# A change to a kernel

A Trainium2 kernel in raw Bass. Each change is traced through the code before it is run; then its result is given, and at the end why.

## The inputs

From the reference program:

~~~python
D_MODEL = 2048
BATCH = 1
SEQ = 512
DEPTH = 1
DEC_BATCH = 8
DEC_SEQ = 1
PAST_LEN = 2048
PAGE_SIZE = 128
MIX_DIM = D_MODEL
CONV_DIM = MIX_DIM // 4
CONV_W = 3
HG_DIM = MIX_DIM // 4
HG_HEADS = 4
HG_DK = HG_DIM // HG_HEADS
HG_CHUNK = 16
HEAD_DIM = 64
ATTN_DIM = MIX_DIM - CONV_DIM - HG_DIM
N_HEADS = ATTN_DIM // HEAD_DIM
N_KV_HEADS = N_HEADS // 4
Q_PER_KV = N_HEADS // N_KV_HEADS
KV_DIM = N_KV_HEADS * HEAD_DIM
WINDOW = 128
N_GROUPS = 4
EXPERTS_PER_GROUP = 4
N_EXPERTS = N_GROUPS * EXPERTS_PER_GROUP
TOP_K = 2
D_EXPERT = D_MODEL // 4
ALPHA = (2 * DEPTH) ** 0.25
BETA = (8 * DEPTH) ** -0.25
LN_EPS = 1e-5
RMS_EPS = 1e-6
SPLIT_SIZES = (CONV_DIM, CONV_DIM, CONV_DIM, HG_DIM, HG_DIM, HG_DIM, HG_DIM, ATTN_DIM, KV_DIM, KV_DIM)
IN_DIM = sum(SPLIT_SIZES)
kernel_name = "hymba_hybrid_conv_hgrn2_swa_hmoe_step"
F32 = jnp.float32
_drawn_inputs = setup_inputs
def setup_inputs(seed: int = 0) -> dict:
    key = jax.random.key(seed)
    ks = jax.random.split(key, 24)
    nrm = lambda k, shape, scale: jax.random.normal(k, shape, F32) * scale
    w_buf = min(WINDOW, PAST_LEN)
    return {
        "x_prompt": nrm(ks[0], (BATCH, SEQ, D_MODEL), 1.0),
        "x_sample": nrm(ks[1], (DEC_BATCH, DEC_SEQ, D_MODEL), 1.0),
        "state_conv": nrm(ks[2], (DEPTH, DEC_BATCH, CONV_W - 1, CONV_DIM), 1.0),
        "state_hgrn": nrm(ks[3], (DEPTH, DEC_BATCH, HG_HEADS, HG_DK, HG_DK), 0.5),
        "cache_k_win": nrm(ks[4], (DEPTH, DEC_BATCH, w_buf, N_KV_HEADS, HEAD_DIM), 1.0),
        "cache_v_win": nrm(ks[5], (DEPTH, DEC_BATCH, w_buf, N_KV_HEADS, HEAD_DIM), 1.0),
        "w_in": nrm(ks[6], (DEPTH, D_MODEL, IN_DIM), D_MODEL ** -0.5),
        "w_out": nrm(ks[7], (DEPTH, MIX_DIM, D_MODEL), BETA * MIX_DIM ** -0.5),
        "conv_w": nrm(ks[8], (DEPTH, CONV_W, CONV_DIM), CONV_W ** -0.5),
        "hg_lb_param": nrm(ks[9], (DEPTH, HG_DIM), 1.0),
        "hg_gain": 1.0 + nrm(ks[10], (DEPTH, HG_DK), 0.02),
        "attn_sinks": nrm(ks[11], (DEPTH, N_HEADS), 1.0),
        "ln1_g": 1.0 + nrm(ks[12], (DEPTH, D_MODEL), 0.02),
        "ln1_b": nrm(ks[13], (DEPTH, D_MODEL), 0.02),
        "w_group": nrm(ks[14], (DEPTH, D_MODEL, N_GROUPS), D_MODEL ** -0.5),
        "b_group": nrm(ks[15], (DEPTH, N_GROUPS), 0.01),
        "w_router": nrm(ks[16], (DEPTH, D_MODEL, N_EXPERTS), D_MODEL ** -0.5),
        "b_router": nrm(ks[17], (DEPTH, N_EXPERTS), 0.01),
        "w_gate": nrm(ks[18], (DEPTH, N_EXPERTS, D_MODEL, D_EXPERT), D_MODEL ** -0.5),
        "w_up": nrm(ks[19], (DEPTH, N_EXPERTS, D_MODEL, D_EXPERT), D_MODEL ** -0.5),
        "w_down": nrm(ks[20], (DEPTH, N_EXPERTS, D_EXPERT, D_MODEL), BETA * D_EXPERT ** -0.5),
        "ln2_g": 1.0 + nrm(ks[21], (DEPTH, D_MODEL), 0.02),
        "ln2_b": nrm(ks[22], (DEPTH, D_MODEL), 0.02),
    }
def setup_inputs(seed=0):
    import zlib
    import numpy as np
    out = dict(_drawn_inputs(seed))
    spreads = {}
    factors = {'hg_gain': 21.57,
     'b_group': 168.698,
     'b_router': 27.406,
     'ln2_g': 20.894,
     'ln2_b': 21.545,
     'attn_sinks': 9.04}
    for name, (base, spread) in spreads.items():
        noise = np.random.default_rng([zlib.crc32(name.encode()), seed]).standard_normal(out[name].shape)
        drawn = base * np.exp(spread * noise) if base else spread * noise
        out[name] = __import__('jax').numpy.asarray(drawn.astype(out[name].dtype))
    for name, factor in factors.items():
        out[name] = (out[name] * factor).astype(out[name].dtype)
    return out
~~~

## The kernel

This version passes the check below. Parts that the changes do not touch are left out, as marked.

~~~python
import math
from contextlib import ExitStack
import numpy as np
import concourse.bass as bass
from concourse import mybir
F32 = mybir.dt.float32
F32R = mybir.dt.float32r
F16 = mybir.dt.float16
I32 = mybir.dt.int32
ALU = mybir.AluOpType
ACT = mybir.ActivationFunctionType
AX = mybir.AxisListType
D = 2048
SEQ, DB = 512, 8
T = SEQ + DB
HALF = T // 2
NT, TT = 5, T // 5
KC = D // 128
NU = 40
# ... lines 20 to 33 left out
def feature_order():
    cc, ch, cb = 512, 1024, 0
    hq, hf, hi, hg = 1536, 2048, 2560, 3072
# ... lines 37 to 42 left out
    for h in range(4):
        out += [np.arange(b + 128 * h, b + 128 * h + 128) for b in (hq, hf, hi, hg)]
# ... lines 45 to 55 left out
NQ = 4 * NU
STEPS = [(l, qb) for l in range(2) for qb in range(4)]
def schedule():
    at = {q: [] for q in range(NQ + 40)}
    for t in range(2):
        b = (24, 56)[t]
        at[b].append(("att_setup", t))
        for i in range(8):
            at[b + 1 + 3 * i].append(("att_scores", 8 * t + i))
            at[b + 4 + 3 * i].append(("att_turn", 8 * t + i))
# ... lines 66 to 81 left out
def build(nc, a, o):
# ... lines 83 to 88 left out
    IDENT = sb("IDENT", [128, 128], F32, 0)
    ONES = sb("ONES", [128, 128], F32, 512)
    NDIST = sb("NDIST", [128, 256], F32, 1024)
    MASK = sb("MASK", [128, 8, 128], F16, 2048)
    NDS = sb("NDS", [64, 2, 128], F32, 4096)
    SM = sb("SM", [128, 512], F32, 5120)
    O_RING = 7168
    RAW = sb("RAW", [128, 2, 2048], F32, O_RING)
    HI = sb("HI", [128, 2, 2048], F32R, O_RING + 16384)
    LO = sb("LO", [128, 2, 2048], F32R, O_RING + 32768)
# ... lines 99 to 101 left out
    O_Y = O_XT + 66560
    Y = sb("Y", [128, KC, T], F32, O_Y)
    O_PR = O_Y + 33280
    PR = sb("PR", [128, 16, T], F32, O_PR)
    O_T = O_PR + 33280
# ... lines 107 to 109 left out
    KCA = sb("KCA", [128, DB, 128], F32, O_T + 10240)
    VCA = sb("VCA", [128, DB, 128], F32, O_T + 14336)
    SELF = sb("SELF", [DB, 2, 128], F32, O_T + 18432)
# ... lines 113 to 169 left out
    HIST = SM[:, 64:128].rearrange("p (j b r) -> p j b r", j=4, b=DB)
    MX = SM[:, 128:144].rearrange("p (k j) -> p k j", j=4)
    MXS = SM[:, 144:150]
    DEC = SM[:, 152:156]
    FS = [SM[:, 160:168], SM[:, 168:176]]
    ST = SM[:, 192:312].rearrange("p (i n s) -> p i n s", i=NT, n=4)
    MV = SM[:, 320:340].rearrange("p (i s) -> p i s", i=NT)
    with ExitStack() as ctx:
        def sem(name):
            return ctx.enter_context(nc.semaphore(name))
        s_const = sem("const_in")
        s_ones = sem("ones_set")
        s_x = [sem(f"x_in{g}") for g in range(8)]
        s_xh = sem("x_hi")
        s_xl = sem("x_lo")
# ... lines 185 to 190 stand in the diff
        s_grp = sem("group_done")
        s_act = sem("act_chain")
        s_dve = sem("dve_chain")
        s_vt_t = sem("v_turned")
        s_vt = sem("v_copied")
        s_sc = sem("scores_ready")
        s_mx = sem("max_ready")
        s_ex = sem("exp_ready")
        s_p = sem("probs_ready")
        s_tp = sem("probs_turned")
        s_pt = sem("probs_t_copied")
        s_pv = sem("pv_ready")
        s_yc = sem("pv_copied")
        s_kc = sem("cache_in")
        s_self = sem("self_rows_in")
        s_w_kv = sem("kv_states_out")
# ... lines 207 to 325 left out
        EBF = small("EBF", [TT, 32])
        EBI = small("EBI", [1, 32], I32)
        def used(eng, u):
            if u < NU:
                eng.wait_ge(s_acc, 2 * u + 2)
            else:
                eng.wait_ge(s_ob, 2 * (u - NU) + 2)
        block = ctx.enter_context(nc.Block())
        def acc(m):
            return BANK[:, m % 3, 0:HALF]
        MB = [BANK[:, 3 + k, :] for k in range(5)]
        def slot(u):
            return PR[:, u % 16, :]
        def passed(eng):
            eng.sem_inc(s_passed, 1)
# ... lines 341 to 356 stand in the diff
            vc = a["cache_v"].rearrange("b s n -> s b n")
# ... lines 358 to 378 stand in the diff
                    sp.wait_ge(h_o, h)
                sp.dma_start(S0[:, :, :], a["s0"][h]).then_inc(h_s0, 16)
            def hg3(h):
                sp.wait_ge(h_st, h + 1)
# ... lines 383 to 403 stand in the diff
            for k in range(2):
                unit(NU + k, a["w_out"][k])
            sp.wait_ge(s_grp, 10)
            sp.wait_ge(h_out, 128)
            sp.dma_start(o["cs"], CVO[:, :, :]).then_inc(c_out, 16)
            sp.wait_ge(c_out, 16)
            def residual(m):
                if m < NRT:
                    sp.wait_ge(s_yl, m + 1)
                else:
                    sp.wait_ge(s_log, (m - NRT) // 4 + 1)
                sp.dma_start(RT[:, m % NRT, :], a["xT"][:, T * m:T * m + T]).then_inc(s_r[m % NRT], 16)
            for m in range(4):
                residual(m)
            def bload(i, m0, w, j):
# ... lines 419 to 421 left out
                        sp.wait_ge(b_lo[(i - NRAW) % NHL], (i - NRAW) // NHL + 1)
                else:
                    sp.wait_ge(b_lo[(2 + i) % NHL], (2 + i) // NHL + 1 + 4 * (j - 1))
                    passed(sp)
                sp.dma_start(RAWB[:, s, :], w).then_inc(b_raw[s], 16)
            for n in range(KC):
                if n + 2 < KC:
                    unit(NU + n + 2, a["w_out"][n + 2])
                if n + 4 < KC:
                    residual(n + 4)
                if n == 0:
                    sp.wait_ge(s_yl, KC)
                    sp.dma_start(WR[:, :, :], a["wr"]).then_inc(s_wr, 16)
                    sp.dma_start(GB1[:, :, :], a["gb1"]).then_inc(s_wr, 16)
                    sp.dma_start(LG[:, :], a["ln1g"]).then_inc(s_lg, 16)
# ... lines 437 to 443 stand in the diff
                bload(i, None, (a["w_gate"], a["w_up"])[i % 2][0, :, 2048 * (i // 2):2048 * (i // 2) + 2048], 0)
            for i in range(NT):
                if i >= NT - NXD:
                    sp.wait_ge(s_x1d, i - NT + NXD + 1)
                else:
                    sp.wait_ge(s_x1, i + 1)
                sp.dma_start(x1_rows[i * TT:(i + 1) * TT, :], R[:, i, :]).then_inc(s_x1w, 16)
            sp.wait_ge(b_yw, 16)
            for i in range(NRAW, 8):
                bload(i, None, (a["w_gate"], a["w_up"])[i % 2][0, :, 2048 * (i // 2):2048 * (i // 2) + 2048], 0)
            sp.wait_ge(r_idx, 1)
            nb = sp.value_load(EBI[0:1, 31:32], min_val=8, max_val=MAXB - 1) + 1
            def gate_up(j, m0):
                e = sp.value_load(EBI[0:1, bass.ds(j, 1)], min_val=0, max_val=NE - 1)
                for i in range(8):
# ... lines 459 to 479 left out
            sp.wait_ge(b_xg, 16 * nb)
            passed(sp)
            sp.wait_ge(b_xl, 4 * nb + 4)
            passed(sp)
            sp.wait_ge(b_yw, 16 * nb + 16)
            passed(sp)
            for i in range(NT):
                for c, dst in ((0, YA), (1, YB)):
                    sp.dma_start(dst[:, i, :], y_rows[c * T + i * TT:c * T + (i + 1) * TT, :]).then_inc(f_in[i], 16)
            for i in (0, 1, 2, 4, 3):
                if i in (2, 3):
                    sp.wait_ge(f_y, i - 1)
                else:
                    sp.wait_ge(f_yd, 3 if i == 4 else i + 1)
                n = TT if i < NT - 1 else TT - DB
# ... lines 495 to 501 stand in the diff
        def _(pool):
            def lo(u):
# ... lines 504 to 513 stand in the diff
            pool.memset(XG[:, :], 0.0).then_inc(s_ones, 1)
            pool.wait_ge(s_lg, 32)
            for i in range(NT - NXD):
                pool.wait_ge(s_nrm, i + 1)
                pool.tensor_tensor(R[:, i, :], R[:, i, :], LG[:, :], ALU.mult).then_inc(s_x1g, 1)
                pool.wait_ge(s_x1g, i + 1)
                pool.tensor_tensor(R[:, i, :], R[:, i, :], LB[:, :], ALU.add).then_inc(s_x1, 1)
            pool.wait_ge(s_ones, 2)
            last_token, last_row = pool.to_reg(T - 1), pool.to_reg(2 * T - 1)
            def gather(j, landed):
                pool.tensor_copy(TIXC[:, :], TIX[:, bass.ds(j, 1)]).then_inc(b_ix, 1)
                pool.wait_ge(b_ix, j + 1)
                passed(pool)
                pool.indirect_dma_start(
                    out=XG[:, :], out_offset=None, in_=x1_rows,
                    in_offset=bass.IndirectOffsetOnAxis(ap=TIXC[:, 0:1], axis=0),
# ... lines 530 to 553 left out
            scatter(nb)
            pool.wait_ge(b_xg, 16 * nb)
            passed(pool)
            for i in range(2, NT):
                pool.wait_ge(f_in[i], 32)
                pool.tensor_tensor(YA[:, i, :], YA[:, i, :], YB[:, i, :], ALU.add).then_inc(f_ab, 1)
            pool.wait_ge(f_ln, 32)
            for i in (2, 3):
                pool.wait_ge(f_g, i + 1)
                pool.tensor_tensor(R[:, i, :], R[:, i, :], LB2[:, :], ALU.add).then_inc(f_y, 1)
        @block.scalar
        def _(act):
            chain = [0]
            def done(ins):
                chain[0] += 1
# ... lines 569 to 575 stand in the diff
            def copy_proj(m):
                u, hf = m // 2, m % 2
                act.wait_ge(s_acc, m + 1)
                if u >= 16 and hf == 0:
# ... lines 580 to 586 stand in the diff
                if u in HG0:
                    scale = DK ** -0.5
                act.activation(PR[:, u % 16, hf * HALF:(hf + 1) * HALF], acc(m), ACT.Copy, scale=scale).then_inc(s_pr, 1)
# ... lines 590 to 596 stand in the diff
            def att_scores(s):
                l, qb = STEPS[s % 8]
                k0 = 128 if qb == 0 else 0
                act.wait_ge(s_mx, s + 1)
                for j in range(4):
                    ins = act.activation(SC[:, j, k0:256], SC[:, j, k0:256], ACT.Exp, bias=MX[:, 1, j:j + 1],
                                         accum_out=MX[:, 3, j:j + 1])
                done(ins)
                act.activation(MX[:, 2, :], MX[:, 2, :], ACT.Exp).then_inc(s_ex, 1)
            def att_turn(s):
                l, qb = STEPS[s % 8]
                h0 = 1 if qb == 0 else 0
                act.wait_ge(s_tp, s + 1)
                if s >= 1:
                    act.wait_ge(s_pv, s)
                for k in range(h0, 2):
                    ins = act.activation(PT[:, k, :, :], MB[2 + k].rearrange("p (c n) -> p c n", c=4), ACT.Copy)
                ins.then_inc(s_pt, 1)
            def smp(s, t):
                if s == 0:
                    act.wait_ge(s_m[0], t + 1)
                    for k in range(2):
                        ins = act.activation(KTS[:, 4 * k:4 * k + 4, :], MB[2 + k].rearrange("p (c n) -> p c n", c=4), ACT.Copy)
                    ins.then_inc(s_m[1], 1)
                elif s == 1:
                    act.wait_ge(s_m[2], t + 1)
                    act.activation(SST[:, 0:32], MB[0][:, 0:32], ACT.Copy)
                    act.activation(SST[:, 32:64], MB[1][:, 0:32], ACT.Copy).then_inc(s_m[3], 1)
# ... lines 625 to 628 left out
                elif s == 3:
                    act.wait_ge(s_m[8], t + 1)
                    act.activation(PST[:, :], MB[3][:, 0:64], ACT.Copy).then_inc(s_m[9], 1)
# ... lines 632 to 655 left out
                act.activation(e[:, :, 0, :], runs(SF[:, :], n)[:, :, 0, :], ACT.Exp).then_inc(h_fac, 1)
            def hg_final(h):
                act.wait_ge(h_vt, h + 1)
                act.activation(VTK[:, :, :], MB[2].rearrange("p (c n) -> p c n", c=4), ACT.Copy).then_inc(h_vtc, 1)
                act.wait_ge(h_acc, 8 * h + 8)
                act.activation(EF[:, 0, 0:SEQ], PF[:, :], ACT.Exp)
                act.activation(EF[:, 1, 0:SEQ], SF[:, :], ACT.Exp).then_inc(h_fin, 1)
            def hg(s, h):
                if s == 1:
                    act.wait_ge(h_kt, h + 1)
                    act.activation(PF[:, :], MB[2], ACT.Copy).then_inc(h_ktc, 1)
                elif s == 3:
                    act.wait_ge(h_gc, h + 1)
                    act.activation(EF[:, 1, :], EF[:, 1, :], ACT.Exp, scale=-1.0).then_inc(h_ge, 1)
                elif s == 5:
# ... lines 671 to 678 stand in the diff
                if q % 2 == 0 and q >= 2:
                    copy_proj(q // 2 - 1)
                if q % 4 == 0 and q // 4 + 1 < NU:
                    hi(q // 4 + 1)
                for what, n in MIX[q]:
                    if what == "att_setup":
                        att_setup(n)
                    elif what == "att_scores":
                        att_scores(n)
                    elif what == "att_turn":
                        att_turn(n)
                    elif what.startswith("smp"):
                        smp(int(what[3:]), n)
                    elif what == "hg_prep":
                        hg_prep(n)
                    elif what == "hg_factor":
                        hg_factor(n)
                    elif what == "hg_final":
                        hg_final(n)
                    elif what in ("hg1", "hg3", "hg5"):
                        hg(int(what[2:]), n)
            hi(NU)
            copy_proj(2 * NU - 1)
            act.wait_ge(s_acc, 2 * NU)
            for c in range(KC):
                if c in (8, 12):
                    act.wait_ge(s_grp, 8 if c == 8 else 10)
                act.activation(XH[:, c, :], Y[:, c, :], ACT.Copy).then_inc(s_yh, 1)
            act.wait_ge(h_out, 128)
            def residual_copies(k):
                act.wait_ge(s_turn, 4 * k + 4)
                for i in range(NT):
                    act.activation(R[:, i, 512 * k:512 * k + 512], BANK[0:TT, 2 + i, :], ACT.Copy).then_inc(s_rcp, 1)
            for n in range(KC):
                if n + 1 < KC:
                    hi(NU + n + 1)
# ... lines 715 to 731 left out
            def bhi(i, m0, j):
# ... lines 733 to 740 left out
                act.activation(HIB[:, s, :], RAWB[:, r, :], ACT.Copy).then_inc(b_hi, 1)
# ... lines 742 to 748 left out
            def token_hi(g, j):
                act.wait_ge(b_tx, 4 * j + g + 1)
                act.activation(XGH[:, 4 * g:4 * g + 4, :], BANK[:, 2 + g % 2, :].rearrange("p (c n) -> p c n", c=4), ACT.Copy).then_inc(b_xh, 1)
            def h_hi(j):
                act.wait_ge(b_th, j + 1)
                act.activation(HTH[:, :, :], BANK[:, 6, :].rearrange("p (c n) -> p c n", c=4), ACT.Copy).then_inc(b_hh, 1)
            def out_copy(n, i, j):
                act.wait_ge(b_used, 12 * j - 3 + i)
                act.activation(YO[:, 512 * n:512 * n + 512], BANK[:, 4 + n % 2, :], ACT.Copy).then_inc(b_y, 1)
# ... lines 758 to 790 left out
            bhi(3, 0, nb)
            for n in range(1, 4):
                out_copy(n, n, nb)
            for i in range(NT):
                act.wait_ge(f_st, i + 1)
                done(act.activation(YA[:, i, :], R[:, i, :], ACT.Square, bias=MV[0:TT, i, 0:1], accum_out=MV[0:TT, i, 1:2]))
                act.activation(MV[0:TT, i, 2:3], MV[0:TT, i, 1:2], ACT.Sqrt, bias=EPS_LN[0:TT, :], scale=1.0 / D).then_inc(f_sd, 1)
                act.wait_ge(f_rs, i + 1)
                act.activation(R[:, i, :], R[:, i, :], ACT.Identity, scale=MV[0:TT, i, 2:3], bias=MV[0:TT, i, 3:4]).then_inc(f_nm, 1)
        @block.vector
        def _(dve):
            chain = [0]
            def done(ins):
                chain[0] += 1
                ins.then_inc(s_dve, 1)
# ... lines 806 to 812 stand in the diff
            done(dve.tensor_tensor(LBT, LBP, LBP, ALU.subtract))
            done(dve.tensor_scalar(LBT, LBT, 1.0, None, ALU.add))
            done(dve.reciprocal(OML, LBT))
            done(dve.tensor_tensor(LBT, LBT, OML, ALU.mult))
            done(dve.tensor_tensor(LB0, LBT, LBT, ALU.subtract))
            done(dve.tensor_scalar(OML, LB0, -1.0, 1.0, ALU.mult, ALU.add))
            def att_scores(s):
                t, (l, qb) = s // 8, STEPS[s % 8]
                k0 = 128 if qb == 0 else 0
                dve.wait_ge(s_sc, s + 1)
                if s >= 1:
                    dve.wait_ge(s_tp, s)
                for j in range(4):
                    h = 8 * t + 4 * l + j
                    src = MB[j // 2].rearrange("p (c n) -> p c n", c=2)[:, j % 2, k0:256]
                    ins = dve.scalar_tensor_tensor(SC[:, j, k0:256], NDIST[:, k0:256], SLOPE[h], src, ALU.mult, ALU.add)
# ... lines 829 to 833 left out
                dve.tensor_tensor(MX[:, 2, :], sk, MX[:, 0, :], ALU.subtract).then_inc(s_mx, 1)
# ... lines 835 to 840 left out
            def att_pv(s):
# ... lines 842 to 844 left out
                dve.tensor_copy(Y[b:b + 64, 4 * t:4 * t + 4, 128 * qb:128 * qb + 128],
                                MB[4][b:b + 64, :].rearrange("p (c n) -> p c n", c=4)).then_inc(s_yc, 1)
            def smp(s, t):
                if s == 2:
                    dve.wait_ge(s_m[4], t + 1)
                    done(dve.tensor_tensor(SSR[:, :], MB[1][0:64, 0:128], NDS[:, t, :], ALU.add))
                    done(dve.tensor_reduce(MXS[0:64, 0:1], SSR[:, :], AX.X, ALU.max))
                    sk = SINKC[0:64, t:t + 1]
                    done(dve.tensor_tensor(MXS[0:64, 0:1], MXS[0:64, 0:1], sk, ALU.max))
                    dve.tensor_scalar(MXS[0:64, 1:2], MXS[0:64, 0:1], -1.0, None, ALU.mult)
                    dve.tensor_tensor(MXS[0:64, 2:3], sk, MXS[0:64, 0:1], ALU.subtract).then_inc(s_m[5], 1)
                    dve.wait_ge(s_m[6], t + 1)
                    done(dve.tensor_tensor(MXS[0:64, 3:4], MXS[0:64, 3:4], MXS[0:64, 2:3], ALU.add))
                    done(dve.reciprocal(MXS[0:64, 3:4], MXS[0:64, 3:4]))
                    dve.tensor_scalar(SSR[:, :], SSR[:, :], MXS[0:64, 3:4], None, ALU.mult).then_inc(s_m[7], 1)
                elif s == 4:
                    dve.wait_ge(s_m[10], t + 1)
                    dve.tensor_copy(Y[:, 4 * t:4 * t + 4, SEQ:T],
                                    MB[4][:, 0:32].rearrange("p (b g) -> p g b", b=DB)).then_inc(s_grp, 1)
            def hg_prep(h):
                q0 = HG0[h]
# ... lines 866 to 872 stand in the diff
                done(dve.reciprocal(f, f))
                done(dve.tensor_scalar(f, f, OML[:, h:h + 1], LB0[:, h:h + 1], ALU.mult, ALU.add))
                dve.tensor_copy(FS[h % 2], f[:, SEQ:T]).then_inc(h_f, 1)
            def hg_k(h):
                f = slot(HG0[h] + 1)
                if h:
                    dve.wait_ge(h_out, 32 * h)
                done(dve.memset(SF[:, :], 0.0))
                dve.wait_ge(h_g, h + 1)
                dve.tensor_scalar(f, f, -1.0, 1.0, ALU.mult, ALU.add).then_inc(h_k, 1)
            def runs(tile, n):
                return tile.rearrange("p (b s n) -> p b s n", s=2, n=n)
            def hg_factor(x):
                h, l = x // 8, x % 8
                q, k = slot(HG0[h]), slot(HG0[h] + 1)
# ... lines 888 to 902 left out
            def hg_level(x):
                h, l = x // 8, x % 8
                dve.wait_ge(h_lev, 8 * h + l + 1)
                if l == 0:
                    m = MASK[:, l:l + 1, :].to_broadcast([128, 4, 128])
                    dve.tensor_tensor(AT[:, :, :], MB[0].rearrange("p (c n) -> p c n", c=4), m, ALU.mult).then_inc(h_acc, 1)
                else:
                    n = 1 << (l - 1)
                    m = runs(MASK[:, l, :], n)[:, :, 1, :].unsqueeze(1).to_broadcast([128, 4, 64 // n, n])
# ... lines 912 to 915 left out
            def hg(s, h):
# ... lines 917 to 955 left out
                elif s == 5:
# ... lines 957 to 959 left out
                    dve.tensor_tensor(Y[:, 8 + h, :], TMP[:, :], g, ALU.mult).then_inc(s_grp, 1)
            def conv(j):
                cc, ch, cb = (slot(CV0[j] + k) for k in range(3))
                dve.wait_ge(s_pr, 2 * CV0[j] + 6)
                y = Y[:, 12 + j, :]
# ... lines 965 to 976 left out
            for q in range(NQ):
                for what, n in MIX[q]:
                    if what == "att_scores":
                        att_scores(n)
                    elif what == "att_pv":
                        att_pv(n)
                    elif what.startswith("smp"):
                        smp(int(what[3:]), n)
                    elif what == "hg_prep":
                        hg_prep(n)
                    elif what == "hg_k":
                        hg_k(n)
                    elif what == "hg_factor":
                        hg_factor(n)
                    elif what == "hg_level":
                        hg_level(n)
                    elif what in ("hg0", "hg1", "hg2", "hg3", "hg4", "hg5"):
                        hg(int(what[2:]), n)
                    elif what == "conv":
                        conv(n)
            for c in range(KC):
# ... lines 998 to 1000 left out
                dve.tensor_tensor(XL[:, c, :], Y[:, c, :], XH[:, c, :].bitcast(F32), ALU.subtract).then_inc(s_yl, 1)
# ... lines 1002 to 1035 left out
            done(tt(LO_G[:, :, :], LO_G[:, :, :], T20[:, :, :], ALU.subtract))
# ... lines 1037 to 1044 left out
            tt(G4[1][:, :, :], gl, bc(col(GM), TT, NT, 4), ALU.subtract).then_inc(r_e, 1)
# ... lines 1046 to 1052 left out
            done(ts(G4[2][:, :, :], G4[0][:, :, :], 0.5, -NEG, ALU.subtract, ALU.mult))
# ... lines 1054 to 1063 left out
            tt(DIF[:, :], V2[:, :], V1[:, :], ALU.subtract).then_inc(r_e, 1)
# ... lines 1065 to 1081 left out
            tt(ONE[:, :, :], GE[:, :, 0:MAXB + 1], GE[:, :, 1:MAXB + 2], ALU.subtract)
# ... lines 1083 to 1112 left out
            def blo(i, m0, j):
                s, r = (i % NHL, i % NRAW) if m0 is None else ((2 + i) % NHL, (2 + i) % NRAW)
                dve.wait_ge(b_hi, i + 1 if m0 is None else 12 * j + i - 3)
                dve.tensor_tensor(LOB[:, s, :], RAWB[:, r, :], HIB[:, s, :].bitcast(F32), ALU.subtract).then_inc(b_lo[s], 1)
# ... lines 1117 to 1121 left out
            def token_lo(g, j):
                dve.wait_ge(b_xh, 4 * j + g + 1)
                dve.tensor_tensor(XGL[:, 4 * g:4 * g + 4, :], BANK[:, 2 + g % 2, :].rearrange("p (c n) -> p c n", c=4),
                                  XGH[:, 4 * g:4 * g + 4, :].bitcast(F32), ALU.subtract).then_inc(b_xl, 1)
            def h_lo(j):
                dve.wait_ge(b_hh, j + 1)
                dve.tensor_tensor(HTL[:, :, :], BANK[:, 6, :].rearrange("p (c n) -> p c n", c=4), HTH[:, :, :].bitcast(F32),
                                  ALU.subtract).then_inc(b_hl, 1)
# ... lines 1130 to 1192 left out
            rstd(3)
            gained(2)
            gained(3)
            rstd(4)
            gained(4)
            shifted(4)
        @block.tensor
        def _(pe):
            def products(bank, hw, lw, hf, c, ready):
                cols = slice(hf * HALF, (hf + 1) * HALF)
                pe.matmul(bank, hw[:, c, :], XH[:, c, cols], start=(c == 0), stop=False)
                pe.matmul(bank, hw[:, c, :], XL[:, c, cols], start=False, stop=False)
                ins = pe.matmul(bank, lw[:, c, :], XH[:, c, cols], start=False, stop=(c == KC - 1))
                if c == KC - 1:
                    ins.then_inc(ready, 1)
# ... lines 1208 to 1217 stand in the diff
                        products(acc(hf), hw, lw, hf, c, s_acc)
            def quarter(u, hf, kq):
# ... lines 1220 to 1226 stand in the diff
                lw = LO[:, u % 2, :].rearrange("p (c n) -> p c n", c=KC)
                for c in range(8 * kq, 8 * kq + 8):
                    products(acc(m), hw, lw, hf, c, s_acc)
            def att_setup(t):
                u0 = ATT0[t]
                pe.wait_ge(s_pr, 2 * u0 + 12)
                pe.wait_ge(s_const, 160)
                if t:
                    pe.wait_ge(s_grp, t)
                for c in range(4):
                    ins = pe.transpose(MB[2][:, 128 * c:128 * c + 128], slot(u0 + 1)[:, 128 * c:128 * c + 128], IDENT[:, :])
                ins.then_inc(s_vt_t, 1)
                for k in range(2):
                    ins = pe.transpose(MB[3][0:DB, 128 * k:128 * k + 128], slot(u0 + k)[:, SEQ:T], IDENT[:, :])
                ins.then_inc(s_vt_t, 1)
            def att_scores(s):
# ... lines 1243 to 1247 left out
                for j in range(4):
                    dst = MB[j // 2].rearrange("p (c n) -> p c n", c=2)[:, j % 2, k0:256]
                    ins = pe.matmul(dst, slot(u0 + 2 + j)[b:b + 64, 128 * qb:128 * qb + 128],
                                    slot(u0)[b:b + 64, 128 * qb - 128 + k0:128 * qb + 128], start=True, stop=True)
                ins.then_inc(s_sc, 1)
            def att_turn(s):
# ... lines 1254 to 1258 left out
                for k in range(1 if qb == 0 else 0, 2):
                    for j in range(4):
                        ins = pe.transpose(MB[2 + k][:, 128 * j:128 * j + 128], SC[:, j, 128 * k:128 * k + 128], IDENT[:, :])
                ins.then_inc(s_tp, 1)
            def att_pv(s):
# ... lines 1264 to 1268 left out
                ks = [1] if qb == 0 else [0, 1]
                for k in ks:
                    ins = pe.matmul(MB[4][b:b + 64, :], VT[:, qb - 1 + k, b:b + 64], PT[:, k, :, :],
                                    start=(k == ks[0]), stop=(k == 1))
                ins.then_inc(s_pv, 1)
            def smp(s, t):
                u0 = ATT0[t]
                if s == 0:
                    pe.wait_ge(s_kc, 32 * (t + 1))
                    pe.wait_ge(s_self, 32 * (t + 1))
                    pe.wait_ge(s_pt, 8 * t + 8)
                    for b in range(DB):
                        ins = pe.transpose(MB[2 + b // 4][:, 128 * (b % 4):128 * (b % 4) + 128], KCA[:, b, :], IDENT[:, :])
# ... lines 1282 to 1291 left out
                elif s == 2:
                    pe.wait_ge(s_m[3], t + 1)
                    pe.transpose(MB[1][0:64, 0:128], SST[:, :], IDENT[:, :]).then_inc(s_m[4], 1)
                elif s == 3:
                    pe.wait_ge(s_m[7], t + 1)
                    pe.transpose(MB[3][:, 0:64], SSR[:, :], IDENT[0:64, 0:64]).then_inc(s_m[8], 1)
                elif s == 4:
                    pe.wait_ge(s_m[9], t + 1)
                    pe.wait_ge(s_yc, 8 * t + 8)
                    for b in range(DB):
                        for l in range(2):
                            c = 32 * l + 4 * b
                            ins = pe.matmul(MB[4][64 * l:64 * l + 64, 4 * b:4 * b + 4], VCA[:, b, 64 * l:64 * l + 64],
                                            PST[:, c:c + 4], start=True, stop=True)
                    ins.then_inc(s_m[10], 1)
            def hg_level(x):
# ... lines 1308 to 1316 left out
                for c in range(4):
                    cols = slice(128 * c, 128 * c + 128)
                    if l == 0:
                        ins = pe.matmul(MB[0][:, cols], k[:, cols], q[:, cols], start=True, stop=True)
                    else:
                        n = 1 << (l - 1)
                        qq = QF[:, z, cols].rearrange("p (b s n) -> p b s n", s=2, n=n)[:, :, 1, :]
                        ins = pe.matmul(MB[l % 2][:, 64 * c:64 * c + 64], QF[:, z, cols], qq, start=True, stop=True)
                ins.then_inc(h_lev, 1)
                if l == 4:
                    v = slot(HG0[h] + 2)
                    for c in range(4):
                        ins = pe.transpose(MB[2][:, 128 * c:128 * c + 128], v[:, 128 * c:128 * c + 128], IDENT[:, :])
                    ins.then_inc(h_vt, 1)
            def spread(h, c):
# ... lines 1332 to 1334 left out
                for b in range(4):
                    t = SEQ + 4 * c + b
                    ins = pe.transpose(MB[4][:, 128 * b:128 * b + 128], v[:, t:t + 1].to_broadcast([128, 128]), IDENT[:, :])
                ins.then_inc(h_vb, 1)
            def hg(s, h):
# ... lines 1340 to 1342 left out
                elif s == 1:
                    pe.wait_ge(h_ks, h + 1)
                    pe.wait_ge(h_vtc, h + 1)
                    for c in range(4):
                        ins = pe.transpose(MB[2][:, 128 * c:128 * c + 128], EF[:, 1, 128 * c:128 * c + 128], IDENT[:, :])
# ... lines 1348 to 1354 left out
                elif s == 4:
# ... lines 1356 to 1358 left out
                    for c in range(4):
                        cols = slice(128 * c, 128 * c + 128)
                        pe.matmul(MB[0][:, cols], VTK[:, c, :], AT[:, c, :], start=True, stop=(c == 0))
                        if c:
                            pe.matmul(MB[0][:, cols], SF[:, 128 * c - 128:128 * c], QF[:, 0, cols], start=False, stop=True)
# ... lines 1364 to 1371 left out
            for q in range(NQ):
# ... lines 1373 to 1376 left out
                for what, n in MIX[q]:
                    if what == "att_setup":
                        att_setup(n)
                    elif what == "att_scores":
                        att_scores(n)
                    elif what == "att_turn":
                        att_turn(n)
                    elif what == "att_pv":
                        att_pv(n)
                    elif what.startswith("smp"):
                        smp(int(what[3:]), n)
                    elif what == "hg_level":
                        hg_level(n)
                    elif what in ("hg0", "hg1", "hg2", "hg4", "hg5"):
                        hg(int(what[2:]), n)
            def turn(n):
# ... lines 1393 to 1396 left out
                    pe.wait_ge(s_rcp, NT * (n // 4))
                for i in range(NT):
                    ins = pe.transpose(BANK[0:TT, 2 + i, 128 * (n % 4):128 * (n % 4) + 128], RT[:, n % NRT, i * TT:(i + 1) * TT], IDENT[:, :])
                ins.then_inc(s_turn, 1)
            def router(k):
                if k == 0:
                    pe.wait_ge(s_gw, 1)
                    for j, w in ((400, GW), (420, WR)):
                        for c in range(KC):
                            pe.matmul(BANK[0:TT, 7, j:j + 20], ONES[:, 0:TT], w[:, c, :], start=(c == 0), stop=(c == KC - 1))
                for i in range(NT):
                    for c in range(4):
                        ins = pe.matmul(BANK[0:TT, 7, 100 * k + 20 * i:100 * k + 20 * i + 20], RT[:, (4 * k + c) % NRT, i * TT:(i + 1) * TT],
                                        GW[:, 4 * k + c, :], start=(c == 0), stop=(c == 3))
                ins.then_inc(s_log, 1)
# ... lines 1412 to 1418 stand in the diff
                lw = LO[:, u % 2, :].rearrange("p (c n) -> p c n", c=KC)
                if n == 0:
                    for c in range(KC):
                        pe.wait_ge(s_yl, c + 1)
                        for hf in range(2):
                            products(BANK[:, hf, 0:HALF], hw, lw, hf, c, s_ob)
                    continue
                for hf in range(2):
                    pe.wait_ge(s_rt, 2 * n + hf - 1)
                    for c in range(KC):
                        products(BANK[:, hf, 0:HALF], hw, lw, hf, c, s_ob)
                    if hf == 0 and n >= 1:
                        turn(n - 1)
                        if n % 4 == 0:
                            router(n // 4 - 1)
# ... lines 1434 to 1452 left out
            def tokens(g, j):
# ... lines 1454 to 1457 left out
                for c in range(4):
                    ins = pe.transpose(BANK[:, 2 + g % 2, 128 * c:128 * c + 128], XG[:, 4 * g + c:D:KC], IDENT[:, :])
# ... lines 1460 to 1477 left out
            def turn_h(j):
# ... lines 1479 to 1481 left out
                for c in range(4):
                    ins = pe.transpose(BANK[:, 6, 128 * c:128 * c + 128], H[:, c:512:4], IDENT[:, :])
# ... lines 1484 to 1510 left out
def kernel(x_prompt, x_sample, state_conv, state_hgrn, cache_k_win, cache_v_win,
           w_in, w_out, conv_w, hg_lb_param, hg_gain, attn_sinks, ln1_g, ln1_b,
# ... lines 1513 to 1517 left out
    arrays = {
        "xT": x.reshape(T, KC, 128).transpose(2, 1, 0).reshape(128, KC * T),
        "w_in": A(w_in)[0][:, feature_order()].reshape(KC, 128, NU, 128).transpose(2, 1, 0, 3).reshape(NU, 128, 2048),
# ... lines 1521 to 1550 left out
    arrays |= {
        "ident": np.eye(128, dtype=f),
        "ndist": np.where((dist >= 0) & (dist < WIN), -dist, NEG).astype(f),
        "mask": np.stack(levels, axis=1).astype(np.float16),
        "nds": (-slope[:, :, None] * (127 - np.arange(128))[None, None, :].astype(f)).astype(f),
# ... lines 1556 to 1565 left out
    outs = {"yp": (SEQ, D), "ys": (DB, D), "cs": (128, 4, 18), "hp": (4, 128, 128), "hs": (4, 128, DB, 128),
            "kp": (2, 128, 128), "vp": (2, 128, 128), "ks": (2, 128, DB, 128), "vs": (2, 128, DB, 128)}
# ... lines 1568 to 1575 left out
    return (
# ... lines 1577 to 1583 left out
        r["ks"].transpose(2, 1, 0, 3).reshape(1, DB, WIN, 4, HD),
        r["vp"].transpose(1, 0, 2).reshape(1, 1, WIN, 4, HD),
        r["vs"].transpose(2, 1, 0, 3).reshape(1, DB, WIN, 4, HD),
    )
~~~

## The check

Each version is built for the chip and then run in the instruction-level simulator with its race detector on. The run must end, and the outputs must be finite and agree with the reference within bounds. A version can fail by a data race, a semaphore race, a deadlock, NaN or inf, wrong values, a read of memory that it has not written, or a refusal by the build. The simulator fills memory that was never written with NaN and refuses most reads of bytes that still belong to an earlier tile.

## Change 1, to the kernel above

~~~diff
--- before.py
+++ after.py
@@ -185,6 +185,8 @@
         s_raw = [sem(f"weights_in{s}") for s in range(2)]
         s_hi = sem("weights_hi")
         s_lo = sem("weights_lo")
+        s_w0 = [sem(f"first_weights_in{k}") for k in range(4)]
+        s_hi0 = sem("first_weights_hi")
         s_lo0 = sem("first_weights_lo")
         s_acc = sem("proj_ready")
         s_pr = sem("proj_copied")
@@ -341,16 +343,21 @@
         @block.sync
         def _(sp):
             def unit(u, w):
-                if u >= 2:
-                    sp.wait_ge(s_lo, u - 1)
+                if u == 2:
+                    sp.wait_ge(s_lo0, 4)
+                elif u > 2:
+                    sp.wait_ge(s_lo, u - 2)
                 sp.dma_start(RAW[:, u % 2, :], w).then_inc(s_raw[u % 2], 16)
             xr = a["xT"].rearrange("p (g n) -> p g n", g=8)
-            unit(0, a["w_in"][0])
-            for g in range(8):
-                sp.dma_start(Y[:, 2 * g:2 * g + 2, :], xr[:, g, :]).then_inc(s_x[g], 16)
+            for k in range(4):
+                sp.dma_start(RAW[:, 0, 512 * k:512 * k + 512], a["w_in"][0, :, 512 * k:512 * k + 512]).then_inc(s_w0[k], 16)
+                for g in (2 * k, 2 * k + 1):
+                    sp.dma_start(Y[:, 2 * g:2 * g + 2, :], xr[:, g, :]).then_inc(s_x[g], 16)
             unit(1, a["w_in"][1])
-            for t, s in ((IDENT, "ident"), (NDIST, "ndist"), (MASK, "mask"), (NDS, "nds")):
+            unit(2, a["w_in"][2])
+            for t, s in ((IDENT, "ident"), (NDIST, "ndist"), (MASK, "mask")):
                 sp.dma_start(t[:], a[s]).then_inc(s_const, 16)
+            sp.dma_start(NDS[:, :, 1:128], a["nds"][:, :, 0:127]).then_inc(s_const, 16)
             for t, s in ((SINK, "sink"), (SINKC[0:64, :], "sinkc"), (GAIN, "gain"), (LBP, "lbp"), (CW, "cw"), (SM[:, 64:128], "hist")):
                 sp.dma_start(t, a[s]).then_inc(s_const, 16)
             kc = a["cache_k"].rearrange("b s n -> s b n")
@@ -358,21 +365,23 @@
             def caches(t):
                 if t:
                     sp.wait_ge(s_grp, t)
-                    sp.wait_ge(s_w_kv, 64 * t)
+                    sp.wait_ge(s_w_kv, 128 * t)
                 for dst, src in ((KCA, kc), (VCA, vc)):
-                    sp.dma_start(dst[0:127, :, :], src[1:128, :, 128 * t:128 * t + 128]).then_inc(s_kc, 16)
+                    sp.dma_start(dst[:, :, :], src[:, :, 128 * t:128 * t + 128]).then_inc(s_kc, 16)
             def att_setup(t):
                 sp.wait_ge(s_vt, 2 * t + 2)
-                sp.dma_start(KCA[127:128, :, :], SELF[:, 0, :]).then_inc(s_self, 16)
-                sp.dma_start(VCA[127:128, :, :], SELF[:, 1, :]).then_inc(s_self, 16)
+                sp.wait_ge(s_kc, 32 * (t + 1))
+                sp.dma_start(KCA[0:1, :, :], SELF[:, 0, :]).then_inc(s_self, 16)
+                sp.dma_start(VCA[0:1, :, :], SELF[:, 1, :]).then_inc(s_self, 16)
                 k_slot = slot(ATT0[t])
                 sp.dma_start(o["kp"][t], k_slot[:, SEQ - WIN:SEQ]).then_inc(s_w_kv, 16)
                 sp.dma_start(o["vp"][t], VT[:, 3, :]).then_inc(s_w_kv, 16)
             def smp0(t):
-                sp.wait_ge(s_kc, 32 * (t + 1))
                 sp.wait_ge(s_self, 32 * (t + 1))
-                sp.dma_start(o["ks"][t], KCA[:, :, :]).then_inc(s_w_kv, 16)
-                sp.dma_start(o["vs"][t], VCA[:, :, :]).then_inc(s_w_kv, 16)
+                for out, src in ((o["ks"][t], KCA), (o["vs"][t], VCA)):
+                    sp.dma_start(out[0:112], src[1:113, :, :]).then_inc(s_w_kv, 16)
+                    sp.dma_start(out[112:127], src[113:128, :, :]).then_inc(s_w_kv, 16)
+                    sp.dma_start(out[127:128], src[0:1, :, :]).then_inc(s_w_kv, 16)
             def hg_states(h):
                 if h:
                     sp.wait_ge(h_out, 32 * h)
@@ -383,21 +392,24 @@
                 sp.dma_start(o["hp"][h], SF[:, 384:512]).then_inc(h_out, 16)
                 sp.wait_ge(h_sn, 2 * h + 2)
                 sp.dma_start(o["hs"][h], S0[:, :, :]).then_inc(h_out, 16)
-            caches(0)
             for q in range(NQ):
-                if q % 4 == 0 and q // 4 + 2 < NU:
+                if q % 4 == 0 and 3 <= q // 4 + 2 < NU:
                     unit(q // 4 + 2, a["w_in"][q // 4 + 2])
+                if q == 5:
+                    caches(0)
+                elif q == 62:
+                    caches(1)
                 for what, n in MIX[q]:
                     if what == "att_setup":
-                        if n == 1:
-                            caches(1)
-                        att_setup(n)
+                        pass
+                    elif what == "att_turn" and n % 8 == 1:
+                        att_setup(n // 8)
                     elif what == "smp0":
                         smp0(n)
                     elif what == "hg_k":
                         if n == 0:
                             sp.wait_ge(s_grp, 2)
-                            sp.wait_ge(s_w_kv, 128)
+                            sp.wait_ge(s_w_kv, 256)
                         hg_states(n)
                     elif what == "hg3":
                         hg3(n)
@@ -437,7 +449,7 @@
                     sp.dma_start(LB[:, :], a["ln1b"]).then_inc(s_lg, 16)
                     for t, s in ((TRI, "tri"), (IOS, "ios"), (THB, "thb"), (IO24, "io24"), (IO4, "io4"), (IO16, "io16"), (CUTS, "cuts"), (VAL, "val"), (LIM, "lim"), (RB, "rb")):
                         sp.dma_start(t[:], a[s]).then_inc(s_rc, 16)
-            sp.wait_ge(s_lo, NU + 16)
+            sp.wait_ge(s_lo, NU + 15)
             for i in range(NRAW):
                 if i == 2:
                     sp.wait_ge(s_ob, 2 * KC)
@@ -495,7 +507,7 @@
                 sp.dma_start(o["yp"][i * TT:i * TT + n, :], R[0:n, i, :]).then_inc(f_out, 16)
             sp.dma_start(o["ys"], R[TT - DB:TT, NT - 1, :]).then_inc(f_out, 16)
             sp.wait_ge(f_out, 16 * (NT + 1))
-            sp.wait_ge(s_w_kv, 128)
+            sp.wait_ge(s_w_kv, 256)
             sp.wait_ge(h_out, 128)
             sp.wait_ge(c_out, 16)
         @block.gpsimd
@@ -504,10 +516,6 @@
                 pool.wait_ge(s_hi, u + 1)
                 pool.tensor_tensor(LO[:, u % 2, :], RAW[:, u % 2, :], HI[:, u % 2, :].bitcast(F32), ALU.subtract).then_inc(s_lo, 1)
             pool.memset(ONES[:, :], 1.0).then_inc(s_ones, 1)
-            pool.wait_ge(s_hi, 1)
-            for k in range(4):
-                cols = slice(512 * k, 512 * k + 512)
-                pool.tensor_tensor(LO[:, 0, cols], RAW[:, 0, cols], HI[:, 0, cols].bitcast(F32), ALU.subtract).then_inc(s_lo if k == 3 else s_lo0, 1)
             for u in range(1, NU + 16):
                 lo(u)
             pool.wait_ge(s_ob, 2 * KC)
@@ -569,7 +577,7 @@
                 ins.then_inc(s_act, 1)
                 act.wait_ge(s_act, chain[0])
             def hi(u):
-                act.wait_ge(s_raw[u % 2], 16 * (u // 2 + 1))
+                act.wait_ge(s_raw[u % 2], 16 * (u // 2 + u % 2))
                 if u >= 2:
                     used(act, u - 2)
                 act.activation(HI[:, u % 2, :], RAW[:, u % 2, :], ACT.Copy).then_inc(s_hi, 1)
@@ -580,7 +588,7 @@
                     g = [0] * 6 + [1] * 6 + [2 + k // 4 for k in range(16)]
                     act.wait_ge(s_grp, g[u - 16] + 1)
                     if u - 16 in (0, 6):
-                        act.wait_ge(s_w_kv, 64 * (1 + (u - 16) // 6))
+                        act.wait_ge(s_w_kv, 128 * (1 + (u - 16) // 6))
                 scale = 1.0
                 if u in range(2, 6) or u in range(8, 12):
                     scale = HD ** -0.5
@@ -590,7 +598,7 @@
             def att_setup(t):
                 act.wait_ge(s_vt_t, 2 * t + 1)
                 if t:
-                    act.wait_ge(s_w_kv, 64 * t)
+                    act.wait_ge(s_w_kv, 128 * t)
                 act.activation(VT[:, :, :], MB[2].rearrange("p (c n) -> p c n", c=4), ACT.Copy).then_inc(s_vt, 1)
                 act.wait_ge(s_vt_t, 2 * t + 2)
                 act.activation(SELF[:, :, :], MB[3][0:DB, 0:256].rearrange("p (c n) -> p c n", c=2), ACT.Copy).then_inc(s_vt, 1)
@@ -671,8 +679,11 @@
                     act.wait_ge(h_ss, h + 1)
                     act.activation(QF[:, 1, 0:SEQ], MB[1], ACT.Sqrt, bias=EPS_RMS, scale=1.0 / DK)
                     act.activation(QF[:, 1, SEQ:T], MB[2][:, 0:DB], ACT.Sqrt, bias=EPS_RMS, scale=1.0 / DK).then_inc(h_rt, 1)
-            hi(0)
             for g in range(8):
+                if g % 2 == 0:
+                    cols = slice(256 * g, 256 * g + 512)
+                    act.wait_ge(s_w0[g // 2], 16)
+                    act.activation(HI[:, 0, cols], RAW[:, 0, cols], ACT.Copy).then_inc(s_hi if g == 6 else s_hi0, 1)
                 act.wait_ge(s_x[g], 16)
                 act.activation(XH[:, 2 * g:2 * g + 2, :], Y[:, 2 * g:2 * g + 2, :], ACT.Copy).then_inc(s_xh, 1)
             for q in range(NQ):
@@ -806,7 +817,12 @@
                 dve.wait_ge(s_dve, chain[0])
             dve.memset(EPS_LN, LN_EPS)
             dve.memset(EPS_RMS, RMS_EPS)
+            dve.memset(NDS[:, :, 0:1], 0.0)
             for g in range(8):
+                if g % 2 == 0:
+                    cols = slice(256 * g, 256 * g + 512)
+                    dve.wait_ge(s_hi if g == 6 else s_hi0, 1 if g == 6 else g // 2 + 1)
+                    dve.tensor_tensor(LO[:, 0, cols], RAW[:, 0, cols], HI[:, 0, cols].bitcast(F32), ALU.subtract).then_inc(s_lo0, 1)
                 dve.wait_ge(s_xh, g + 1)
                 dve.tensor_tensor(XL[:, 2 * g:2 * g + 2, :], Y[:, 2 * g:2 * g + 2, :], XH[:, 2 * g:2 * g + 2, :].bitcast(F32), ALU.subtract).then_inc(s_xl, 1)
             dve.wait_ge(s_const, 160)
@@ -866,7 +882,7 @@
                 f = slot(q0 + 1)
                 dve.wait_ge(s_pr, 2 * q0 + 8)
                 if h == 0:
-                    dve.wait_ge(s_w_kv, 128)
+                    dve.wait_ge(s_w_kv, 256)
                 dve.tensor_scalar(f, f, -44.0, None, ALU.max).then_inc(h_clamp, 1)
                 dve.wait_ge(h_e, h + 1)
                 done(dve.tensor_scalar(f, f, 1.0, None, ALU.add))
@@ -1208,10 +1224,10 @@
             def first_unit():
                 hw = HI[:, 0, :].rearrange("p (c n) -> p c n", c=KC)
                 lw = LO[:, 0, :].rearrange("p (c n) -> p c n", c=KC)
-                pe.wait_ge(s_hi, 1)
                 for c in range(KC):
                     if c % 4 == 0:
-                        pe.wait_ge(s_lo0, c // 4 + 1) if c < 12 else pe.wait_ge(s_lo, 1)
+                        pe.wait_ge(s_hi0, c // 4 + 1) if c < 12 else pe.wait_ge(s_hi, 1)
+                        pe.wait_ge(s_lo0, c // 4 + 1)
                     if c % 2 == 0:
                         pe.wait_ge(s_xl, c // 2 + 1)
                     for hf in range(2):
@@ -1220,7 +1236,7 @@
                 m = 2 * u + hf
                 if hf == 0 and kq == 0:
                     pe.wait_ge(s_hi, u + 1)
-                    pe.wait_ge(s_lo, u + 1)
+                    pe.wait_ge(s_lo, u)
                 if kq == 0 and m >= 3:
                     pe.wait_ge(s_pr, m - 2)
                 hw = HI[:, u % 2, :].rearrange("p (c n) -> p c n", c=KC)
@@ -1412,7 +1428,7 @@
             for n in range(KC):
                 u = NU + n
                 pe.wait_ge(s_hi, u + 1)
-                pe.wait_ge(s_lo, u + 1)
+                pe.wait_ge(s_lo, u)
                 if n == 0:
                     pe.wait_ge(s_pr, 2 * NU)
                 hw = HI[:, u % 2, :].rearrange("p (c n) -> p c n", c=KC)
~~~

### Trace

1. Hunks in order.
- New semaphores `s_w0[0..3]` and `s_hi0`.
- SP `unit` waits: `s_lo0` 4 for u=2, `s_lo` u-2 above. RAW slot 0 arrives in four pieces between the x loads, and `unit(2)` is hoisted. NDS is loaded into columns 1:128.
- Caches: all 128 rows of KCA/VCA are loaded, the self row moves from partition 127 to 0, and ks/vs go out in three pieces each.
- SP loop: `caches(0)` at q=5, `caches(1)` at q=62, the SP part of `att_setup` at `att_turn` 1 and 9.
- Wait constants: `s_w_kv` 64→128 and 128→256; `s_lo` NU+16→NU+15.
- Pool loses the LO slot 0 block.
- ACT: `hi` threshold, four-piece HI slot 0.
- DVE: `memset` of NDS column 0, four-piece LO slot 0.
- PE: `first_unit`, `quarter` and the output loop wait on new counts.

2. Weight DMA counts. `unit(0)` is gone, so `s_raw[0]` first rises at unit 2. `hi(u)` waits `16 * (u // 2 + u % 2)`: u=1 gives 16 (first on slot 1), u=2 gives 16 (first on slot 0), u=3 gives 32 (second on slot 1), u=4 gives 32, u=54 gives 432 (27th: 2,4..54), u=55 gives 448 (28th: 1,3..55). All agree, and each is the full increment of its DMA. Two loads of one slot cannot overlap, because `unit` u waits for `lo(u-2)`.

3. `s_lo` counts. Pool runs `lo(1)` to `lo(55)`, one increment each, so s_lo = u after `lo(u)`. SP u=3 waits 1 (`lo(1)` has read RAW slot 1), u=20 waits 18, u=55 waits 53. PE waits `s_lo` u. The final SP wait, NU+15 = 55, is the total. A hidden wait for 56 cannot be judged from the page; no printed line has one.

4. First unit. ACT increments `s_hi0` at g=0,2,4 and `s_hi` at g=6. DVE waits `s_hi0` 1, 2, 3, then `s_hi` 1, with columns 0:512, 512:1024, 1024:1536, 1536:2048, the same slices ACT wrote. PE at c=0,4,8 waits `s_hi0` 1,2,3 and at c=12 `s_hi` 1, plus `s_lo0` 1..4. A piece holds four chunks of 128 columns, which matches `c % 4`. `s_xl` still covers XH and XL.

5. Could `unit(2)` overwrite RAW slot 0 while it is being read? It waits `s_lo0` 4. DVE finished its fourth subtraction, and that one waited for ACT's fourth copy. Both readers are done.

6. Could Pool's `lo(2)` hit LO slot 0 while PE reads it? `lo(2)` waits `s_hi` 3; `hi(2)` waits `used(act, 0)`, s_acc 2, the end of unit 0 on PE. PE itself waited for all DVE writes. Ordered. The removed Pool wait on `s_hi` 1 covered only the removed block; `lo(1)` waits `s_hi` 2.

7. Does the hoisted SP wait close a cycle? `s_lo0` 4 needs ACT's g=6 copy and DVE's earlier XL steps, which need `s_w0` 0..3 and x groups 0..5. All are issued before SP waits. DVE's wait for `s_const` 160 comes after its loop. No cycle. The const DMAs number 3+1+6 = 10, hence 160.

8. NDS. Host column i holds -slope*(127-i). NDS column r>=1 is host r-1, distance 128-r, which is the distance of cache row r with the new token at 128. Column 0 is the self row, distance 0, set by `dve.memset(NDS[:, :, 0:1], 0.0)`. DMA and memset touch disjoint bytes. Is the memset complete before DVE reads it in `smp` 2? It has no semaphore, and the Trainium skill warns that DRAIN alone does not protect a same-engine read. Here many later DVE instructions stand between, with waits on `s_dve`, and DVE is strict FIFO by the ScalarE/VectorE rule. The stale-read hazard is gone.

9. Self row. The full-row cache DMA writes partition 0 too, so it now overlaps the SELF DMA. The Trainium skill says two DMAs on one queue are not ordered; `sp.wait_ge(s_kc, 32 * (t + 1))` stands between. For t=0 that is 32 after two loads, for t=1 it is 64. KCA and VCA both have key 0 = self, so scores and values permute alike; softmax over the 128 keys does not depend on order, and old cache row 0 is overwritten before PE's `s_self` wait passes.

10. Outputs. out[0:112] = rows 1:113, out[112:127] = rows 113:128, out[127] = row 0: 112+15+1 = 128 rows, with self last as the reference order wants. Increments: two (kp, vp) plus six per t = 8 DMAs = 128. Waits of 128 and 256 are full totals. Could t=1's increments fill the 128? SP issues them only after `caches(1)` itself passed `s_w_kv` 128.

11. Loop placement. `att_turn` 1 is placed at 24+4+3 = 31 and `att_turn` 9 at 56+7 = 63; `caches(1)` at 62 precedes it, provided MIX keeps these places (its lines are left out). At 62, `s_grp` 1 is due: PE already waits for it in `att_setup(1)` at 56. `smp0(0)` must come before 62 on SP; PE needs `smp` 4 before its q=56 wait could pass, so it does.

12. Reuse hazards from the delay. kp reads slot 0 of PR later, at q=31; `copy_proj` of u=16 waits 128 at q=34 or later. ACT's `att_setup(1)` writes VT and SELF after 128; SELF's readers ended since SP `smp0(0)` waited `s_self` 32 before issuing ks/vs. SP waits `s_vt` 2 before ACT can raise it to 3, since ACT first needs 128. For t=1, u=22 waits 256 at q=90, while `att_turn` 15 is at 81 and `smp0(1)` follows; SP needs only work from q<=84. No cycle.

13. KCA reload for t=1 waits `s_grp` 1 (PE has read KCA and VCA) and 128 (outputs have read them). Later overlays wait 256 on SP and DVE, and ACT has passed 256 at u=22.

14. Five more semaphores are added; the full count is not printed. Operands are legal: DVE and ACT take SBUF only in the new instructions, and partition starts at 1 and 113 appear only in DMAs.

15. Weighing: no fault is found. The riskiest new access is the SELF DMA onto partition 0 over the cache load, closed by the `s_kc` wait in `att_setup`; next is `unit(2)` onto RAW slot 0, closed by `s_lo0` 4. What remains is hidden text (MIX, semaphore total). The forecast is a pass.

Verdict before the run: it passes the check (chance of passing: 88 in 100).

### Result

The version passed the check. It also gave the right result on a Trainium2 chip.

## Why change 1 passed

A near version failed with a semaphore race:

~~~text
SemaphoreRace: Pool (I-641) increments semaphore 115:weights_lo from 1 to 2 and is not ordered after SP (I-163)'s wait for it >= 1, which can be met by DVE (I-1974) (incremented it to 1) and also by this update: on hardware the wait may pass after either.
~~~

From that version to this one:

~~~diff
--- before.py
+++ after.py
@@ -344,6 +344,8 @@
         def _(sp):
             def unit(u, w):
-                if u >= 2:
-                    sp.wait_ge(s_lo, u - 1)
+                if u == 2:
+                    sp.wait_ge(s_lo0, 4)
+                elif u > 2:
+                    sp.wait_ge(s_lo, u - 2)
                 sp.dma_start(RAW[:, u % 2, :], w).then_inc(s_raw[u % 2], 16)
             xr = a["xT"].rearrange("p (g n) -> p g n", g=8)
@@ -448,5 +450,5 @@
                     for t, s in ((TRI, "tri"), (IOS, "ios"), (THB, "thb"), (IO24, "io24"), (IO4, "io4"), (IO16, "io16"), (CUTS, "cuts"), (VAL, "val"), (LIM, "lim"), (RB, "rb")):
                         sp.dma_start(t[:], a[s]).then_inc(s_rc, 16)
-            sp.wait_ge(s_lo, NU + 16)
+            sp.wait_ge(s_lo, NU + 15)
             for i in range(NRAW):
                 if i == 2:
@@ -821,5 +823,5 @@
                     cols = slice(256 * g, 256 * g + 512)
                     dve.wait_ge(s_hi if g == 6 else s_hi0, 1 if g == 6 else g // 2 + 1)
-                    dve.tensor_tensor(LO[:, 0, cols], RAW[:, 0, cols], HI[:, 0, cols].bitcast(F32), ALU.subtract).then_inc(s_lo if g == 6 else s_lo0, 1)
+                    dve.tensor_tensor(LO[:, 0, cols], RAW[:, 0, cols], HI[:, 0, cols].bitcast(F32), ALU.subtract).then_inc(s_lo0, 1)
                 dve.wait_ge(s_xh, g + 1)
                 dve.tensor_tensor(XL[:, 2 * g:2 * g + 2, :], Y[:, 2 * g:2 * g + 2, :], XH[:, 2 * g:2 * g + 2, :].bitcast(F32), ALU.subtract).then_inc(s_xl, 1)
@@ -1226,5 +1228,5 @@
                     if c % 4 == 0:
                         pe.wait_ge(s_hi0, c // 4 + 1) if c < 12 else pe.wait_ge(s_hi, 1)
-                        pe.wait_ge(s_lo0, c // 4 + 1) if c < 12 else pe.wait_ge(s_lo, 1)
+                        pe.wait_ge(s_lo0, c // 4 + 1)
                     if c % 2 == 0:
                         pe.wait_ge(s_xl, c // 2 + 1)
@@ -1235,5 +1237,5 @@
                 if hf == 0 and kq == 0:
                     pe.wait_ge(s_hi, u + 1)
-                    pe.wait_ge(s_lo, u + 1)
+                    pe.wait_ge(s_lo, u)
                 if kq == 0 and m >= 3:
                     pe.wait_ge(s_pr, m - 2)
@@ -1427,5 +1429,5 @@
                 u = NU + n
                 pe.wait_ge(s_hi, u + 1)
-                pe.wait_ge(s_lo, u + 1)
+                pe.wait_ge(s_lo, u)
                 if n == 0:
                     pe.wait_ge(s_pr, 2 * NU)
~~~

The easiest place to break was the completion count for LO slot 0, whose subtraction moved from Pool to DVE. The next units' subtractions stay on Pool.

In the near version, DVE's fourth piece incremented `s_lo`, as did Pool's `lo(1)`. SP's `unit(2)` waited `s_lo` for `u - 1`, which is 1. The message names exactly this: SP's wait for >= 1 "can be met by DVE" or by Pool's update, and nothing orders the two. The rule that decides, stated by the message, is that a wait must not be satisfiable by either of two unordered increments.

The likely harm on hardware: Pool's increment arrives first, and the DMA overwrites RAW slot 0 while DVE still reads its last piece (not run).

Here `s_lo` and `s_lo0` each have one producer. DVE ends every piece with `.then_inc(s_lo0, 1)`, and `unit(2)` waits `sp.wait_ge(s_lo0, 4)`, the full count. Only Pool raises `s_lo`, from `lo(1)` to `lo(55)`. So every threshold drops by one: `u - 2` on SP, `u` in both PE loops, `NU + 15` before the expert loads. `first_unit` takes its last piece from `s_lo0` 4. Before the change, Pool made all the increments of `s_lo`, unit 0 included, in its own order, which protected the old count.

The trace in hindsight. The forecast was right. Steps 3, 4 and 5 decided it: `s_lo` = u from Pool alone, `s_lo0` 1 to 4 from DVE, and `unit(2)` behind `s_lo0` 4. They count the producers correctly but never ask whether two engines could satisfy one wait, the near version's fault.

Step 12 is loose in "`copy_proj` of u=16 waits 128 at q=34 or later": m is 32, and `copy_proj(q // 2 - 1)` reaches it only at q=66.

Steps 11 and 12 rested on the left-out MIX for the place of `smp0`, and step 12's "q<=84" is a guess. The pass settles the doubts about a hidden `s_lo` wait for 56, the semaphore total and a cycle through those places. The chip run gave the right result as well.

To carry over. When part of a loop's work moves to another engine, check that no wait can be met by either of two unordered increments from the two engines, and recount every wait on the old semaphore.
